# A change to a kernel

A Trainium2 kernel in raw Bass. Each change is traced through the code before it is run; then its result is given, and at the end why.

## The inputs

From the reference program:

~~~python
D_MODEL = 1024
BATCH = 1
SEQ = 512
DEPTH = 1
D_INNER = D_MODEL
M_WIDTH = D_INNER // 2
M_HEADS = 4
M_HEAD_DIM = M_WIDTH // M_HEADS
H_WIDTH = D_INNER - M_WIDTH
H_GROUPS = 8
HYENA_ORDER = 2
N_DIR = 2
CHUNK = 128
FILTER_EMB = 33
FILTER_HIDDEN = 64
N_SIN = 3
DECAY_TARGET = 1e-2
FAST_DECAY_PCT = 0.3
SLOW_DECAY_PCT = 1.5
D_FF = 4 * D_MODEL
N_GATE = 2 * N_DIR * M_HEADS
EPS = 1e-6
OFF_MQ = 0
OFF_MK = OFF_MQ + M_WIDTH
OFF_HV = OFF_MK + M_WIDTH
OFF_HX1 = OFF_HV + H_WIDTH
OFF_HX2 = OFF_HX1 + H_WIDTH
N_CONV = OFF_HX2 + H_WIDTH
OFF_MV = N_CONV
OFF_MO = OFF_MV + M_WIDTH
OFF_GATE = OFF_MO + M_WIDTH
N_IN = OFF_GATE + N_GATE
CHUNK_2 = 64
HEAD_DIM = 64
POOL_WINDOWS = (2, 4, 8, 16)
POOL_WIDTH = D_MODEL // 4
POOL_GROUP = POOL_WIDTH // len(POOL_WINDOWS)
DSA_WIDTH = 3 * D_MODEL // 8
DSA_HEADS = DSA_WIDTH // HEAD_DIM
FOX_WIDTH = 3 * D_MODEL // 8
FOX_HEADS = FOX_WIDTH // HEAD_DIM
MIX_WIDTH = POOL_WIDTH + DSA_WIDTH + FOX_WIDTH
IDX_HEADS = 8
IDX_DIM = 32
def setup_inputs(seed=0):
    out = dict(first_inputs(seed))
    for name, value in second_inputs(seed + 1).items():
        if name != "x":
            out[name + "_2"] = value
    return out
def setup_inputs(seed=0):
    import zlib
    import numpy as np
    out = dict(_drawn_inputs(seed))
    spreads = {}
    factors = {'norm_g_2': 8.0, 'pool_scale_2': 4.036, 'fox_bf_2': 2.813, 'final_g_2': 2.805}
    for name, (base, spread) in spreads.items():
        noise = np.random.default_rng([zlib.crc32(name.encode()), seed]).standard_normal(out[name].shape)
        drawn = base * np.exp(spread * noise) if base else spread * noise
        out[name] = __import__('jax').numpy.asarray(drawn.astype(out[name].dtype))
    for name, factor in factors.items():
        out[name] = (out[name] * factor).astype(out[name].dtype)
    return out
~~~

## The kernel

This version passes the check below. Parts that the changes do not touch are left out, as marked.

~~~python
from contextlib import ExitStack
import numpy as np
import concourse.bass as bass
from concourse import mybir
F32 = mybir.dt.float32
F32R = mybir.dt.float32r
ALU = mybir.AluOpType
ACT = mybir.ActivationFunctionType
AX_X = mybir.AxisListType.X
P = 128
S = 512
NT = S // P
# ... lines 13 to 22 left out
EMB, FHID = 33, 64
DFF = 4 * D
NFF = DFF // P
# ... lines 26 to 52 left out
def weight_groups():
    def ch(n0, cols):
        return [(("cv", n0 + j), "ch", P * j, P) for j in range(cols // P)]
    def tok(name, c0, n):
        return [((name, t), f"tok{t}", c0, n) for t in range(NT)]
    def many(name, cols, c0=0):
        return [((name, j), "ch", c0 + P * j, P) for j in range(cols // P)]
    return {
        "hv": ("w_in", 1024, 512, ch(8, 512)),
# ... lines 62 to 68 left out
        "out1": ("w_out", 512, 512, tok("mx01", 0, 512)),
        "index": ("w_in_2", OFF_IQ, 296, many("iq", IH * ID) + [(("ik", 0), "ch", 256, ID + IH)]),
# ... lines 71 to 82 left out
GROUPS = weight_groups()
GROUP_ORDER = ["hv", "hx1", "hx2", "mq", "mk", "mv", "mo", "out0", "out1", "index", "fq", "fk", "fg", "fv",
               "dq", "dk", "dv", "pool", "dg", "fin0", "fin1"]
K_ORDER = {"out0": (4, 5, 6, 7, 0, 1, 2, 3), "fin0": (0, 1, 6, 7, 2, 5, 3, 4)}
N_BEFORE = 9
UP = 4 * N_BEFORE
DOWN = UP + NFF
PIECE = {g: 4 * n + (2 * NFF if n >= N_BEFORE else 0) for n, g in enumerate(GROUP_ORDER)}
# ... lines 91 to 96 left out
def psum_order():
    def group(g):
        return [name for name, *_ in GROUPS[g][3]]
    def turned(lo, hi):
        return [("cvT", n) for n in range(lo, hi)]
    def norm(s):
        return [("nT", s, t, half) for t in range(NT) for half in range(2)]
    def spectrum(q):
        return [(c, q, f, odd) for f in range(NF) for c in "US" for odd in range(2)]
    def begin(h):
# ... lines 107 to 113 stand in the diff
    o += spectrum(0) + group("mk") + [("y", 0, t) for t in range(NT)] + [("gcol",), ("decay",), ("kt", 0)] + group("mv")
    o += begin(0) + spectrum(1) + [("kt", 1)] + group("mo") + [("y", 1, t) for t in range(NT)]
    o += begin(1) + [("kt", 2)] + end(0) + begin(2) + [("kt", 3)] + end(1)
    o += begin(3) + end(2) + [("yT", j) for j in range(MH, ND)] + end(3)
    o += group("out0") + [("yT", j) for j in range(MH)] + group("out1") + norm(1)
    o += [("ff1", f) for f in range(NFF)] + [("ff2", n) for n in range(2 * NT)]
    o += norm(2) + group("index") + group("fq") + [("iw", 0)]
    for i, g in enumerate(("fk", "fg", None), 1):
        o += [("ix", i, h) for h in range(IH)] + (group(g) if g else [])
    o += [("ff", 0)] + group("fv")
    for n, (kind, h) in enumerate(HEADS):
# ... lines 125 to 127 left out
        if n in BETWEEN:
            o += group(BETWEEN[n])
    o += [("mix_pool", j) for j in range(PW // P)] + [("mT", j) for j in (3, 4, 5)] + group("fin0")
# ... lines 131 to 133 left out
    o += [("mT", 2)] + group("fin1")
# ... lines 135 to 139 left out
def bank_table():
# ... lines 141 to 143 left out
    last = order.index(GROUPS["fin0"][3][0][0])
    held = [n % 8 for n in range(last, last + NT)]
    others = [b for b in range(8) if b not in held]
    for n, name in enumerate(order):
        b = n % 8 if n < last + NT else others[n % 4]
# ... lines 149 to 181 left out
def build_program(nc, a, out):
    BANK = bank_table()
    with ExitStack() as ctx:
# ... lines 185 to 195 left out
        fcol = sb("fcol", [FHID, 6])
# ... lines 197 to 253 left out
        filt_w4, window, window_b = at(0, 2 * S * 2, parts=FHID), at(16, NT, S), at(24, S)
        hidden = at(26, S, parts=FHID)
        taps_b = [at(28 + 2 * n, S) for n in range(2)]
        sin_arg, sin_turn = at(48, S, parts=FHID), at(50, S, parts=FHID)
        zT = at(52, S, parts=EMB)
        filt_w = [at(54, FHID, parts=EMB), at(54.25, FHID, parts=FHID), at(54.5, FHID, parts=FHID)]
        colrows, frows = at(55, P, parts=N_ROWS), at(55.5, FHID, parts=6)
# ... lines 261 to 285 left out
        gtok = {"f": at(58, NT, AW), "d": at(22, NT, AW)}
        otok = {"f": at(64, NT, AW), "d": at(46, NT, AW)}
        prob = [at(70 + 5 * n, 10 * P) for n in range(3)]
        probT = [at(85 + 5 * n, 10, P) for n in range(2)]
        nf_bc = [at(95 + 2 * n, S) for n in range(2)]
        f_f, f_a, f_n = (at(99 + 2 * n, S, parts=AH) for n in range(3))
        pvT, pgT = at(12, 2, S), at(16, 2, S)
        win = [at(28 + 2 * n, S) for n in range(3)] + [at(0, S)]
        inv_count = at(2, 2, S)
# ... lines 295 to 301 stand in the diff
                PIECE["fin1"]: beside(95, 104), PIECE["fin1"] + 1: beside(58, 64)}
        AHEAD = 4
        act_ahead = [[main_split[:, kb * 256:kb * 256 + S] for kb in (80 + 4 * f, 82 + 4 * f)] for f in range(AHEAD)]
        def act_parts(f):
            return act_ahead[f] if f < AHEAD else [v[:, (f - AHEAD) % ND, :] for v in (xh, xl)]
        ps = [ctx.enter_context(nc.psum_tensor(f"bank{n}", [P, 512], F32)) for n in range(8)]
        bank_full = [sem(f"bank_full{n}") for n in range(8)]
        bank_free = [sem(f"bank_free{n}") for n in range(8)]
        raw_loaded = [sem(f"raw_loaded{n}") for n in range(2)]
# ... lines 311 to 314 left out
        (ld_cols, ld_masks, ld_fcols, ld_filter, ld_filt_w4, ld_window, ld_dft, ld_rows, ld_gate, ld_fb, ld_mix_post,
         ld_mlp_post, ld_final, ld_pool, ld_count, stored) = (sem("ld_" + n) for n in (
             "cols masks fcols filter filt_w4 window dft rows gate fb mix_post mlp_post final pool count stored").split())
# ... lines 318 to 324 left out
        sin_arg_ready, hidden_ready, taps_ready = (sem(n) for n in "sin_arg_ready hidden_ready taps_ready".split())
# ... lines 326 to 350 left out
        def counts(n):
            if PIECE["out1"] <= n < DOWN or n >= PIECE["fin1"]:
# ... lines 353 to 355 left out
        def used(eng, n):
            if counts(n):
                eng.wait_ge(piece_used, counted[n])
            elif UP <= n < DOWN:
                full(eng, ("ff1", n - UP))
            elif DOWN <= n < DOWN + NFF:
                full(eng, ("ff2", 2 * NT - 1))
            else:
                g = [g for g in GROUP_ORDER if PIECE[g] <= n < PIECE[g] + 4][0]
                full(eng, GROUPS[g][3][-1][0])
        def place_free(eng, n):
            before = [m for m in range(n % 2, n, 2) if m not in SIDE]
            if n not in SIDE and before:
                used(eng, before[-1])
        def piece_shape(n):
            split = SIDE[n] if n in SIDE else [w[:, n % 2, :] for w in (wh, wl)]
            if UP <= n < DOWN + NFF:
                return raw[:, n // 2 % 2, n % 2 * D:(n % 2 + 1) * D], split
            cols = [GROUPS[g][2] for g in GROUP_ORDER if PIECE[g] <= n < PIECE[g] + 4][0]
            return (raw[:, n // 2 % 2, 0:4 * cols].rearrange("p (k c) -> p k c", k=4)[:, n % 2 * 2:n % 2 * 2 + 2, :],
                    [w[:, 0:2 * cols].rearrange("p (k c) -> p k c", k=2) for w in split])
        def low_part(eng, n):
            src, (hi, lo) = piece_shape(n)
            eng.wait_ge(high_ready, n + 1)
            eng.tensor_tensor(lo, src, hi.bitcast(F32), ALU.subtract).then_inc(split_ready, 1)
        XT_ORDER = [("nT", 0, t, half) for t in range(NT) for half in range(2)]
        XT_ORDER += [("yT", j) for j in (4, 5, 6, 7, 0, 1, 2, 3)]
        XT_ORDER += [("nT", s, t, half) for s in (1, 2) for t in range(NT) for half in range(2)]
        XT_ORDER += [("mix_pool", j) for j in range(PW // P)] + [("mT", j) for j in (3, 4, 5, 0, 1, 2)]
        XH = {name: n + 1 for n, name in enumerate(XT_ORDER)}
        XL = {name: n + 1 for n, name in enumerate(nm for nm in XT_ORDER if nm[0] in ("nT", "mix_pool"))}
# ... lines 387 to 395 left out
        NORMS = {0: (ROW_MIX_PRE, 0, xn_first), 1: (ROW_MLP_PRE, 2, xn_mlp), 2: (ROW_NORM2, 4, mixed)}
        x_tok = a["x"].rearrange("b (t p) d -> p (b t) d", p=P)
        out_tok = out.rearrange("b (t p) d -> p (b t) d", p=P)
        def vec(name, n):
            return a[name].rearrange("(r p) -> r p", p=P) if n else a[name]
        group_at = {g: n for n, g in enumerate(GROUP_ORDER)}
        block = ctx.enter_context(nc.Block())
        @block.sync
        def _(sp):
            def load_unit(u, parts):
                if u >= 2:
# ... lines 407 to 418 stand in the diff
                    for i in range(2):
                        k0, k1 = ks[4 * half + 2 * i:4 * half + 2 * i + 2]
                        parts.append((to[:, 2 * i:2 * i + 2, :], src[:, k0:k1 + 1:k1 - k0, :]))
                    load_unit(u, parts)
            sp.dma_start(masks[:, :, :], a["c_masks"].rearrange("m p n -> p m n")).then_inc(ld_masks, 16)
            for t in range(NT):
                sp.dma_start(x[:, t, :], x_tok[:, t, :]).then_inc(ld_x[t], 16)
            for name, row in (("norm_mix_pre", ROW_MIX_PRE), ("conv_b", ROW_CONV_B), ("norm_mlp_pre", ROW_MLP_PRE),
                              ("mlstm_norm_w", ROW_MLSTM_W), ("hyena_norm_w", ROW_HYENA_W), ("norm_g_2", ROW_NORM2),
                              ("pool_scale_2", ROW_POOL)):
                src = a[name] if name[-2:] != "_2" else a[name].rearrange("l n -> (l n)")
# ... lines 430 to 435 stand in the diff
            sp.dma_start(zT, a["c_z"]).then_inc(ld_filter, 16)
            for n in range(3):
# ... lines 438 to 444 stand in the diff
            for c in range(2):
                sp.dma_start(dft_in[:, c], a["c_dft_in"][c].rearrange("(t p) f -> p t f", p=P)).then_inc(ld_dft, 16)
            sp.dma_start(rows_c[:, :], a["c_rows"]).then_inc(ld_rows, 16)
            for kind in range(2):
                for d in range(2):
                    o = (2 * d + kind) * MH
                    sp.dma_start(gbias[d * MH:(d + 1) * MH, kind:kind + 1],
                                 a["b_gates"][o:o + MH].rearrange("(r o) -> r o", o=1)).then_inc(ld_rows, 16)
            sp.dma_start(fbias[:, :], a["fox_bf_2"].rearrange("l (r o) -> (l r) o", o=1)).then_inc(ld_rows, 16)
# ... lines 454 to 456 left out
            for g in GROUP_ORDER[1:7]:
                weights(g)
            weights("out0")
# ... lines 460 to 466 left out
            weights("out1")
# ... lines 468 to 480 left out
            weights("index")
            weights("fq")
# ... lines 483 to 489 left out
            for g in ("fk", "fg", "fv"):
                weights(g)
            full(sp, ("ix", NT - 1, IH - 1))
            sp.dma_start(inv_count, a["c_inv_count"].rearrange("(j p) s -> p j s", p=P)).then_inc(ld_count, 16)
            for g in GROUP_ORDER[group_at["dq"]:]:
                weights(g)
# ... lines 496 to 500 left out
        def _(pe):
            order = psum_order()
            at_tile = [0]
            def tile(name):
                assert order[at_tile[0]] == name, (order[at_tile[0]], name)
                at_tile[0] += 1
                b, k = BANK[name]
                if k:
                    pe.wait_ge(bank_free[b], k)
                return ps[b]
            def made(ins, name):
                ins.then_inc(bank_full[BANK[name][0]], 1)
# ... lines 513 to 517 left out
            def project(g, pieces=range(4)):
                ks = K_ORDER.get(g, range(ND))
                for i in pieces:
                    n = PIECE[g] + i
                    pe.wait_ge(split_ready, n + 1)
                    w = piece_shape(n)[1]
                    for name, kind, c0, cols in GROUPS[g][3]:
                        if i == 0:
                            tile(name)
                        bank = ps[BANK[name][0]]
                        for kk in range(2):
                            k = ks[2 * i + kk]
                            part = [v[:, kk, c0:c0 + cols] for v in w]
                            if kind == "ch":
                                o, left, right = bank[0:cols, :], part, (xh[:, k, :], xl[:, k, :])
                            else:
                                tok = slice(int(kind[3:]) * P, (int(kind[3:]) + 1) * P)
                                o, left, right = bank[:, 0:cols], (xh[:, k, tok], xl[:, k, tok]), part
                            mm = product(o, left, right, i + kk == 0, i == 3 and kk == 1)
                        if i == 3:
                            made(mm, name)
                    if i < 3:
                        mm.then_inc(piece_used, 1)
            def project_by_tile(g, between):
                names = [name for name, *_ in GROUPS[g][3]]
                for name in names:
                    tile(name)
                for t, name in enumerate(names):
                    tok = slice(t * P, (t + 1) * P)
                    for i in range(4):
                        n = PIECE[g] + i
                        pe.wait_ge(split_ready, n + 1)
                        w = piece_shape(n)[1]
                        for kk in range(2):
                            k = 2 * i + kk
                            mm = product(ps[BANK[name][0]][:, :], (xh[:, k, tok], xl[:, k, tok]), [v[:, kk, :] for v in w],
                                         k == 0, k == ND - 1)
# ... lines 555 to 577 stand in the diff
                        part = [v[:, kk, c0:c0 + width] for v in w]
                        mm = product(bank[0:width, cols], part, (xh[:, k, cols], xl[:, k, cols]), k == 0, k == ND - 1)
                    if tokens[0] and i == 3:
                        made(mm, name)
                if tokens[0] and i < 3:
                    mm.then_inc(piece_used, 1)
            def wait_x(names):
                for name in names:
                    if name in XL:
                        pe.wait_ge(xl_ready, XL[name])
                    else:
                        taken(pe, name)
            def project_part(g, i):
                wait_x([CHANNELS[g][k] for k in K_ORDER[g][2 * i:2 * i + 2]])
                project(g, [i])
            def turn_tiles(s, t):
                return [tile(("nT", s, t, half)) for half in range(2)]
            def turn_norm(s, t, tiles=None):
                pe.wait_ge(xn_ready, NT * s + t + 1)
                xn = NORMS[s][2]
                for half, o in enumerate(tiles or turn_tiles(s, t)):
                    for d in range(4):
                        mm = pe.transpose(o[:, d * P:(d + 1) * P], xn[:, t, (4 * half + d) * P:(4 * half + d + 1) * P], ident)
                    made(mm, ("nT", s, t, half))
# ... lines 602 to 623 stand in the diff
                mm = product(o[0:GF + ND2, :], (gate_wh[:, k, :], gate_wl[:, k, :]), (xh[:, k, :], xl[:, k, :]),
                             k == 0, k == ND - 1)
# ... lines 626 to 632 stand in the diff
                for t in range(NT):
                    for d in range(2):
                        j = 2 * d + q
                        made(pe.matmul(tile(("ft", q, t, d))[:, :], hidden[:, t * P:(t + 1) * P],
                                       filt_w4[:, j * HALF:(j + 1) * HALF], start=True, stop=True), ("ft", q, t, d))
            def transform(name, c, f, odd, source):
                o = tile(name)
                for t in (2 * odd, 2 * odd + 1):
                    mm = pe.matmul(o[:, :], dft_in[:, c, t, f * P:(f + 1) * P], source[:, t, :],
                                   start=(t == 2 * odd), stop=(t == 2 * odd + 1))
                made(mm, name)
# ... lines 644 to 650 left out
            def turn_conv(lo):
                for n in range(lo, lo + 4):
# ... lines 653 to 657 left out
                    made(mm, ("cvT", n))
            project("hx1")
            turn_conv(8)
            project("hx2")
            turn_conv(12)
            project("mq")
# ... lines 664 to 673 left out
            def back(q):
                pe.wait_ge(spec_ready, NF * (q + 1))
                for t in range(NT):
# ... lines 677 to 682 left out
                    made(mm, ("y", q, t))
            spectrum(0)
            project("mk")
# ... lines 686 to 692 left out
            made(mm, ("gcol",))
            pe.wait_ge(dblk_ready, 1)
            made(pe.matmul(tile(("decay",))[:, 0:ND2 * NT], ones8[:, :], dblk[:, :, :].rearrange("k r c -> k (r c)"),
                           start=True, stop=True), ("decay",))
            def turn_keys(h):
# ... lines 698 to 701 left out
                made(mm, ("kt", h))
            def head_begin(h):
                o = tile(("s", h))
                pe.wait_ge(q_ready, h + 1)
                for c in range(NT):
                    cs = slice(c * P, (c + 1) * P)
                    mm = pe.matmul(o[:, cs], kT[:, h, cs], qT[:, h, cs], start=True, stop=True)
                made(mm, ("s", h))
                for d in range(2):
# ... lines 711 to 714 left out
                    made(pe.matmul(o[:, :], ident, cut, start=False, stop=True), ("bc", h, d))
# ... lines 716 to 722 left out
                    made(mm, ("up", h, d))
            def head_end(h):
                for d in range(2):
# ... lines 726 to 731 left out
                    made(mm, ("in", h, d))
# ... lines 733 to 736 left out
                    for m in range(2):
# ... lines 738 to 742 left out
                        made(mm, ("nd", h, d, m))
            def turn_out(j):
# ... lines 745 to 755 left out
                made(mm, ("yT", j))
            turn_keys(0)
            project("mv")
# ... lines 759 to 761 left out
            project("mo")
# ... lines 763 to 782 left out
            project_by_tile("out1", lambda t: turn_earlier(1, t))
            first = [BANK[("ff1", f)] for f in range(8)]
            def up_part(j, cols):
                b = first[j % 8][0]
                w = [v.rearrange("p (k n) -> p k n", k=ND) for v in piece_shape(UP + j)[1]]
                for k in range(ND):
                    mm = product(ps[b][:, cols], [v[:, k, :] for v in w], (xh[:, k, cols], xl[:, k, cols]), k == 0, k == ND - 1)
                return mm
            def project_up(j, cols, tokens):
# ... lines 792 to 794 left out
                mm = up_part(j, cols)
                if tokens[0]:
                    mm.then_inc(bank_full[b], 1)
            project_renewed(1, project_up)
            at_tile[0] += NFF
            for j in range(4, 8):
# ... lines 801 to 803 left out
                up_part(j, slice(0, S)).then_inc(bank_full[b], 1)
            with pe.Fori(1, NFF // 8) as i:
                for j in range(8):
# ... lines 807 to 809 left out
                    up_part(8 + j, slice(0, S)).then_inc(bank_full[b], 1)
            down = [tile(("ff2", n)) for n in range(2 * NT)]
            def down_part(f, n):
                t, half = n // 2, n % 2
                w = piece_shape(DOWN + f)[1]
                tok = slice(t * P, (t + 1) * P)
# ... lines 816 to 818 left out
                pe.wait_ge(split_ready, DOWN + f + 1)
                pe.wait_ge(act_split, f + 1)
                if f < NFF - 4:
                    for n in range(2 * NT):
                        mm = down_part(f, n)
                    mm.then_inc(piece_used, 1)
            for n in range(2 * NT):
                for f in range(NFF - 4, NFF):
                    mm = down_part(f, n)
# ... lines 828 to 834 stand in the diff
            o = tile(("iw", 0))
            own = slice(ID, ID + IH)
            for t in range(NT):
                mm = pe.transpose(o[:, t * IH:(t + 1) * IH], iw_T[:, t * P:(t + 1) * P], ident[own, own])
            made(mm, ("iw", 0))
            for i, g in enumerate(("fk", "fg", None), 1):
                for h in range(IH):
                    o = tile(("ix", i, h))
                    r = ID * (h % 4)
                    made(pe.matmul(o[:, 0:(i + 1) * P], iqT[r:r + ID, h // 4, i * P:(i + 1) * P],
                                   ikT[r:r + ID, 0:(i + 1) * P], start=True, stop=True), ("ix", i, h))
                if g:
                    project(g)
# ... lines 848 to 851 left out
            made(mm, ("ff", 0))
            project("fv")
            def scores(kind, h):
                if kind == "f":
                    pe.wait_ge(nf_ready, 1)
                    made(pe.matmul(tile(("nF", h))[:, :], ident8[0:AH, h:h + 1].broadcast_to([AH, P]), f_n, start=True, stop=True), ("nF", h))
# ... lines 858 to 862 left out
                for i in range(NT):
# ... lines 864 to 868 left out
                    made(mm, (kind + "s", h, i))
            def values(n, kind, h):
                pr, pt = prob[n % 3], probT[n % 2]
                at0 = 0
                for i in range(NT):
# ... lines 874 to 877 left out
                    made(mm, (kind + "T", h, i))
# ... lines 879 to 890 left out
                made(mm, (kind + "o", h))
            for n, (kind, h) in enumerate(HEADS):
# ... lines 893 to 895 left out
                if n in BETWEEN:
                    project(BETWEEN[n])
            pe.wait_ge(ld_pool, 16 * 4)
            for j in range(PW // P):
                pe.wait_ge(win_ready, j + 1)
                made(pe.matmul(tile(("mix_pool", j))[:, :], pool_w[:, j, :], win[2 + j], start=True, stop=True),
                     ("mix_pool", j))
            def turn_heads(j):
# ... lines 904 to 908 left out
                made(mm, ("mT", j))
# ... lines 910 to 923 left out
        def _(ac):
# ... lines 925 to 938 left out
            def normed(s, t):
                _, n, xn = NORMS[s]
                ac.wait_ge(rstd_ready[n], t + 1)
                ac.activation(xn[:, t, :], x[:, t, :], ACT.Copy, scale=rstd[:, n, t:t + 1]).then_inc(xn_ready, 1)
            def take_norm(s, t):
                for half in range(2):
                    name = ("nT", s, t, half)
                    taken(ac, name)
                    v = turned[(XL[name] - 1) % 4].rearrange("p (d n) -> p d n", d=4)
                    ac.activation(xh[:, 4 * half:4 * half + 4, t * P:(t + 1) * P], v, ACT.Copy).then_inc(xh_ready, 1)
            def high(n):
                src, (hi, _) = piece_shape(n)
# ... lines 951 to 953 left out
            def highs(g, *pieces):
                for i in pieces:
                    high(PIECE[g] + i)
            def renew(s, product, after):
# ... lines 958 to 961 left out
                for t in range(NT):
# ... lines 963 to 965 left out
                    if t >= 2:
                        take_norm(s, t - 2)
# ... lines 968 to 972 left out
                take_norm(s, NT - 2)
                high(after + 1)
                take_norm(s, NT - 1)
            def sine(n):
                ac.wait_ge(sin_arg_ready, n + 1)
                ac.activation(hidden, sin_arg, ACT.Sin).then_inc(hidden_ready, 1)
# ... lines 979 to 993 left out
                q, j = (n - 8) // 4, n % 4
                full(ac, ("K", q if n < 12 else 1, 1, NF - 1, 1))
                free(ac.activation(sig[q][:, :, j * P:(j + 1) * P],
                                   full(ac, name)[:, :].rearrange("p (t c) -> p t c", t=NT), ACT.Copy), name)
            for t in range(NT + 1):
                if t < NT:
                    ac.wait_ge(ld_x[t], 16)
                    square_x(0, t)
                if t >= 1:
# ... lines 1003 to 1015 stand in the diff
            def take_even(o, name):
                free(ac.activation(o, full(ac, name)[:, :], ACT.Copy), name)
            def take_spectrum(q):
                for f in range(NF):
                    if q or f:
                        ac.wait_ge(wave_used, NF * q + f)
                    for c in range(2):
                        take_even(wave[c], ("US"[c], q, f, 0))
# ... lines 1024 to 1027 left out
            highs("hx1", 2, 3)
            highs("hx2", 0, 1)
# ... lines 1030 to 1036 left out
            highs("hx2", 2, 3)
            highs("mq", 0, 1)
# ... lines 1039 to 1047 left out
            highs("mq", 2, 3)
            highs("mk", 0, 1)
# ... lines 1050 to 1054 left out
            highs("mk", 2, 3)
            highs("mv", 0, 1)
# ... lines 1057 to 1108 left out
            highs("mv", 2, 3)
            highs("mo", 0, 1)
# ... lines 1111 to 1117 left out
            highs("mo", 2, 3)
            highs("out0", 0, 1)
# ... lines 1120 to 1140 left out
            highs("out0", 2)
            highs("out0", 3)
            take_out(2)
            take_out(3)
            highs("out1", 0, 1)
            for t in range(NT):
                square(1, 0, t, full(ac, ("mx00", t))[:, :])
            highs("out1", 2, 3)
# ... lines 1149 to 1161 left out
            with ac.Fori(1, NFF // 8 - 1) as i:
                for j in range(8):
                    relu_up(i, j)
                    src, (hi, _) = piece_shape(UP + j + 2 + 8)
                    ac.wait_ge(raw_loaded[(j + 2) // 2 % 2], 64 * i + 32 * ((UP + j + 2) // 4 + 1))
                    ac.activation(hi, src, ACT.Copy).then_inc(high_ready, 1)
            def act_part(f):
# ... lines 1169 to 1171 left out
                elif f >= AHEAD:
# ... lines 1173 to 1187 left out
            highs("index", 0, 1, 2, 3)
            renew(2, lambda t, half: ("ff2", 2 * t + half), PIECE["fq"])
# ... lines 1190 to 1205 left out
            def take(g):
                for name, kind, _, _ in GROUPS[g][3]:
# ... lines 1208 to 1211 left out
                    elif what in ("fk", "dk"):
                        i = ac.activation(qkT[what][:, j, :], o[:, :], ACT.Copy)
                    elif what in ("fv", "dv"):
                        i = ac.activation(vtok[what[0]][:, j, :], o[:, 0:AW], ACT.Copy)
                    elif what in ("fg", "dg"):
# ... lines 1217 to 1219 left out
                    elif what == "pv":
                        ac.wait_ge(sel_ready, NT - 1)
                        i = ac.activation(pvT[:, j, :], o[:, :], ACT.Copy)
                    elif what == "pg":
# ... lines 1224 to 1227 left out
            highs("fq", 2, 3)
            highs("fk", 0, 1)
            take("fq")
            relus(1)
            highs("fk", 2, 3)
            highs("fg", 0, 1)
            take("fk")
            relus(2)
            highs("fg", 2, 3)
            highs("fv", 0, 1)
# ... lines 1238 to 1242 left out
            highs("fv", 2, 3)
            highs("dq", 0, 1)
# ... lines 1245 to 1270 left out
            for n, (kind, h) in enumerate(HEADS):
# ... lines 1272 to 1276 left out
                if n in BETWEEN:
                    g = BETWEEN[n]
                    highs(g, 2, 3)
                    highs(GROUP_ORDER[group_at[g] + 1], 0, 1)
# ... lines 1281 to 1289 left out
            highs("fin0", 2)
            take_probs(len(HEADS) - 1, *HEADS[-1])
            highs("fin0", 3)
            take_heads(2)
            highs("fin1", 0, 1, 2, 3)
# ... lines 1295 to 1299 left out
        def _(ve):
            done = stepper(ve, dve_step)
            def take_norm(s, t):
                row = NORMS[s][0]
                for half in range(2):
                    name = ("nT", s, t, half)
                    n = XL[name] - 1
                    weight = scol(row + 4 * half, 4).rearrange("p (d o) -> p d o", o=1).broadcast_to([P, 4, P])
                    if n >= 4:
                        ve.wait_ge(xl_ready, n - 3)
                    free(ve.tensor_tensor(turned[n % 4].rearrange("p (d n) -> p d n", d=4),
                                          full(ve, name)[:, :].rearrange("p (d n) -> p d n", d=4), weight, ALU.mult), name)
            def split_norm(s, t):
                for half in range(2):
                    name = ("nT", s, t, half)
                    v = turned[(XL[name] - 1) % 4].rearrange("p (d n) -> p d n", d=4)
                    at_x = (slice(None), slice(4 * half, 4 * half + 4), slice(t * P, (t + 1) * P))
                    ve.wait_ge(xh_ready, XH[name])
                    ve.tensor_tensor(xl[at_x], v, xh[at_x].bitcast(F32), ALU.subtract).then_inc(xl_ready, 1)
            def lows(g, *pieces):
                for i in pieces:
                    low_part(ve, PIECE[g] + i)
# ... lines 1322 to 1328 left out
            def sine_arg(n):
                name = ("f", n)
                free(ve.tensor_scalar(sin_arg, full(ve, name)[0:FHID, :], fcol[:, n:n + 1], fcol[:, 3 + n:4 + n],
                                      ALU.add, ALU.mult), name)
                taken(ve, name)
                done(ve.tensor_scalar(sin_turn, sin_arg, 1.0 / (2 * np.pi), MAGIC, ALU.mult, ALU.add))
                done(ve.tensor_scalar(sin_turn, sin_turn, MAGIC, None, ALU.subtract))
                for part in (TWO_PI_HI, TWO_PI_LO):
                    done(ve.scalar_tensor_tensor(out=sin_arg, in0=sin_turn, scalar=-part, in1=sin_arg,
                                                 op0=ALU.mult, op1=ALU.add))
                ve.tensor_scalar(sin_arg, sin_arg, PI, -PI, ALU.min, ALU.max).then_inc(sin_arg_ready, 1)
            free(ve.tensor_copy(colv[:, :], full(ve, ("cols",))[:, 0:N_ROWS]), ("cols",))
            taken(ve, ("cols",))
            take_norm(0, 0)
            take_norm(0, 1)
            split_norm(0, 0)
# ... lines 1345 to 1364 stand in the diff
                    taken(ve, ("cv", n))
                    u, c = proj[:, n % 4, :], conv[n]
                    done(ve.scalar_tensor_tensor(out=c[:, 1:S], in0=u[:, 0:S - 1], scalar=scol(ROW_CONV_W + n),
                                                 in1=c[:, 1:S], op0=ALU.mult, op1=ALU.add))
                    ve.scalar_tensor_tensor(out=c[:, 0:S - 1], in0=u[:, 1:S], scalar=scol(ROW_CONV_W + 2 * NCT + n),
                                            in1=c[:, 0:S - 1], op0=ALU.mult, op1=ALU.add).then_inc(conv_ready, 1)
            short_conv(8)
            ve.wait_ge(ld_window, 32)
            n = 0
# ... lines 1374 to 1435 left out
            lows("hx1", 2, 3)
            lows("hx2", 0)
# ... lines 1438 to 1442 left out
            taken(ve, ("gate",))
# ... lines 1444 to 1448 left out
            lows("hx2", 1)
            short_conv(12)
            lows("hx2", 2)
# ... lines 1452 to 1456 left out
            for c in range(NT):
                cs = slice(c * P, (c + 1) * P)
                done(ve.tensor_tensor_scan(r_m[:, cs], r_e[:, cs], r_e[:, cs], m_start[:, c:c + 1], ALU.max, ALU.max))
                last = slice((c + 1) * P - 1, (c + 1) * P)
                done(ve.tensor_tensor(m_start[:, c + 1:c + 2], r_m[:, last], r_b[:, last], ALU.add))
            lows("hx2", 3)
            lows("mq", 0, 1)
# ... lines 1464 to 1473 left out
            lows("mq", 2)
# ... lines 1475 to 1483 left out
            lows("mq", 3)
            lows("mk", 0, 1)
            short_conv(0)
            products(0, 0)
            lows("mk", 2)
            products(0, 1)
            lows("mk", 3)
            combine(0, 0)
            combine(0, 1)
            lows("mv", 0, 1)
# ... lines 1494 to 1496 left out
            lows("mv", 2, 3)
            lows("mo", 0, 1)
# ... lines 1499 to 1573 left out
            lows("mo", 2)
            combine(1, 0)
            lows("mo", 3)
            combine(1, 1)
            lows("out0", 0, 1)
# ... lines 1579 to 1596 left out
            lows("out0", 2)
            mlstm_norm(3)
            split_out(2)
            lows("out0", 3)
            split_out(3)
            lows("out1", 0, 1)
            def weigh(s, t, half, name, count):
                cols = slice(half * 512, (half + 1) * 512)
                ve.wait_ge(sumsq_ready[2 * s - 1], count)
                free(ve.tensor_tensor(mixed[:, t, cols], full(ve, name)[:, :], row_bc[:, cols], ALU.mult), name)
            def add(s, t):
                for _, name, _ in products_of(s, t):
# ... lines 1609 to 1611 left out
                for half in range(2):
                    cols = slice(half * 512, (half + 1) * 512)
                    ve.scalar_tensor_tensor(out=x[:, t, cols], in0=mixed[:, t, cols], scalar=rstd[:, 2 * s - 1, t:t + 1],
                                            in1=x[:, t, cols], op0=ALU.mult, op1=ALU.add).then_inc(x_ready, 1)
            def renew(s, after):
# ... lines 1617 to 1620 left out
                for t in range(NT):
                    weigh(s, t, *products_of(s, t)[1])
                    add(s, t)
                    if t >= 2:
                        split_norm(s, t - 2)
                    if t + 1 < NT:
                        weigh_first(t + 1)
                    if t >= 1:
                        take_norm(s, t - 1)
                low_part(ve, after)
                split_norm(s, NT - 2)
                take_norm(s, NT - 1)
                low_part(ve, after + 1)
                split_norm(s, NT - 1)
# ... lines 1635 to 1641 left out
            lows("out1", 2, 3)
            low_part(ve, UP)
            low_part(ve, UP + 1)
            renew(1, UP + 2)
            for j in range(2, 8):
                low_part(ve, UP + j + 2)
# ... lines 1648 to 1656 left out
            for j in range(8):
                low_part(ve, DOWN - 8 + j + 2)
                if j >= 8 - AHEAD:
                    act_part(j - 8 + AHEAD)
            for f in range(NFF):
                if f + AHEAD < NFF:
                    act_part(f + AHEAD)
                if f + 2 < NFF:
                    low_part(ve, DOWN + f + 2)
            lows("index", 0, 1, 2, 3)
            ve.wait_ge(ld_mlp_post, 16)
            renew(2, PIECE["fq"])
# ... lines 1669 to 1672 left out
            for i in range(1, NT):
                w = (i + 1) * P
                sc = score[:, i - 1, 0:w]
                for h in range(IH):
# ... lines 1677 to 1681 left out
                    else:
                        ins = ve.scalar_tensor_tensor(out=sc, in0=r, scalar=iw[:, i, h:h + 1], in1=sc, op0=ALU.mult, op1=ALU.add)
# ... lines 1684 to 1760 left out
            ve.wait_ge(split_ready, PIECE["fin0"] + 2)
            lows("fin0", 2)
            outputs(len(HEADS) - 1, *HEADS[-1])
            lows("fin0", 3)
            split_heads(2)
            lows("fin1", 0, 1, 2, 3)
# ... lines 1767 to 1777 left out
        def _(po):
            done = stepper(po, pool_step)
            def root(o, i, n, ready):
                done(po.tensor_scalar(o, i, 1.0 / n, EPS, ALU.mult, ALU.add))
                po.tensor_tensor(o, o, minus_half[:, 0:o.shape[1]], ALU.pow).then_inc(ready, 1)
            def norm_root(s, t, count):
                po.wait_ge(sumsq_ready[s], count)
                r = rstd[:, s, t:t + 1]
                done(po.tensor_scalar(r, sumsq[:, s, 0, t:t + 1], sumsq[:, s, 1, t:t + 1], EPS, ALU.add, ALU.add))
                po.tensor_tensor(r, r, minus_half[:, 0:1], ALU.pow).then_inc(rstd_ready[s], 1)
            def renew_roots(s, count):
# ... lines 1789 to 1794 stand in the diff
            po.wait_ge(consts_set, 3)
            for t in range(NT):
                norm_root(0, t, 2 * t + 2)
            for w in (gate_wh, gate_wl):
                po.memset(w[:, :, ND2:GF].bitcast(F32), 0.0).then_inc(gate_w_ready, 1)
            po.wait_ge(ld_gate, 16)
            for kind in range(2):
                src = gate_w[:, :, :].rearrange("p k (d j c) -> p k d j c", d=2, j=2)[:, :, :, kind, :]
# ... lines 1803 to 1808 stand in the diff
                    taken(po, ("ft", q, t, 0))
                    taken(po, ("ft", q, t, 1))
                    f, b = tap_sum[q][:, t, :], taps_b[n % 2]
                    po.tensor_tensor(tap_dif[q][:, t, :], b, f, ALU.subtract)
                    po.tensor_tensor(f, f, b, ALU.add).then_inc(taps_ready, 1)
                    n += 1
            def mirror(q, f):
                n = NF * q + f
                um, sm = wave_minus[f]
# ... lines 1818 to 1880 left out
            renew_roots(1, lambda t: NT + t + 1)
            first = [BANK[("ff1", f)] for f in range(8)]
            for n in range(4):
                po.engine_nop().then_inc(act_ready, 1)
            with po.Fori(0, NFF // 8) as i:
                for j in range(8):
                    b, k = first[j]
                    po.wait_ge(bank_free[b], i + (k + 1))
                    r = relu[j % 4]
# ... lines 1890 to 1898 stand in the diff
                lows(g, 0, 1, 2, 3)
            lows("dg", 0, 1)
            def gate(kind):
                for n in range(AH):
                    taken(po, (kind + "o", n))
                    for t in range(NT):
                        taken(po, (kind + "g", t))
                    o = otok[kind][:, :, n * HD:(n + 1) * HD]
                    po.tensor_tensor(o, o, gtok[kind][:, :, n * HD:(n + 1) * HD], ALU.mult).then_inc(og_ready, 1)
# ... lines 1908 to 1922 left out
            lows("dg", 2, 3)
            lows("fin0", 0, 1)
            gate("f")
            gate("d")
# ... lines 1927 to 1941 left out
~~~

## The check

Each version is built for the chip and then run in the instruction-level simulator with its race detector on. The run must end, and the outputs must be finite and agree with the reference within bounds. A version can fail by a data race, a semaphore race, a deadlock, NaN or inf, wrong values, a read of memory that it has not written, or a refusal by the build. The simulator fills memory that was never written with NaN and refuses most reads of bytes that still belong to an earlier tile.

## Change 1, to the kernel above

~~~diff
--- before.py
+++ after.py
@@ -107,7 +107,7 @@
         return [("s", h)] + [(what, h, d) for d in range(2) for what in ("bc", "up")]
     def end(h):
         return [(what, h, d) + m for d in range(2) for what, m in (("in", ()), ("nd", (0,)), ("nd", (1,)))]
-    o = [("cols",)] + norm(0)[:4] + [("fcols",), ("f", 0)] + norm(0)[4:] + [("f", 1), ("gate",), ("f", 2)] + group("hv")
+    o = [("cols",)] + norm(0) + group("hv") + [("fcols",), ("f", 0), ("f", 1), ("gate",), ("f", 2)]
     o += [("ft", q, t, d) for q in range(2) for t in range(NT) for d in range(2)]
     o += [("K", q, c, f, odd) for q in range(2) for c in range(2) for f in range(NF) for odd in range(2)]
     o += group("hx1") + turned(8, 12) + group("hx2") + turned(12, 16) + group("mq") + turned(16, 20)
@@ -295,7 +295,8 @@
         pooled = [at(99 + 2 * n, S) for n in range(2)]
         def beside(*kbs):
             return [main_split[:, kb * 256:kb * 256 + 1024] for kb in kbs]
-        SIDE = {PIECE["out1"]: beside(32, 36), PIECE["out1"] + 1: beside(40, 44),
+        SIDE = {PIECE["hv"] + 2: beside(56, 60), PIECE["hv"] + 3: beside(64, 68),
+                PIECE["out1"]: beside(32, 36), PIECE["out1"] + 1: beside(40, 44),
                 UP: beside(64, 68), UP + 1: beside(72, 76),
                 DOWN + NFF - 4: beside(0, 4), DOWN + NFF - 3: beside(8, 12),
                 **{PIECE["index"] + i: beside(16 + 8 * i, 20 + 8 * i) for i in range(4)},
@@ -407,12 +408,12 @@
                     sp.wait_ge(split_ready, 2 * u - 2)
                 for to, source in parts:
                     sp.dma_start(to, source).then_inc(raw_loaded[u % 2], 16)
-            def weights(g):
+            def weights(g, halves=range(2)):
                 weight, c0, n, tiles = GROUPS[g]
                 src = a[weight] if weight[-2:] != "_2" else a[weight].rearrange("l k n -> (l k) n")
                 src = src.rearrange("(k p) n -> p k n", p=P)[:, :, c0:c0 + n]
                 ks = K_ORDER.get(g, range(ND))
-                for half in range(2):
+                for half in halves:
                     u = PIECE[g] // 2 + half
                     to = raw[:, u % 2, 0:4 * n].rearrange("p (k c) -> p k c", k=4)
                     parts = []
@@ -430,6 +431,7 @@
                 src = src.rearrange("(r p) -> r p", p=P)
                 sp.dma_start(colrows[row:row + src.shape[0], :], src).then_inc(ld_cols, 16)
             sp.dma_start(colrows[0:3 * NCT, :], a["conv_w"].rearrange("w (r p) -> (w r) p", p=P)).then_inc(ld_cols, 16)
+            weights("hv", [0])
             for n in range(3):
                 sp.dma_start(frows[n:n + 1, :], a[f"filt_b{n + 1}"].rearrange("(a n) -> a n", a=1)).then_inc(ld_fcols, 16)
             sp.dma_start(frows[3:6, :], a["filt_freq"]).then_inc(ld_fcols, 16)
@@ -438,7 +440,7 @@
                 sp.dma_start(filt_w[n], a[f"filt_w{n + 1}"]).then_inc(ld_filter, 16)
             sp.dma_start(gate_w[:, :, :], a["w_in"].rearrange("(k p) n -> p k n", p=P)[:, :, OFF_GATE:OFF_GATE + 16])\
               .then_inc(ld_gate, 16)
-            weights("hv")
+            weights("hv", [1])
             sp.dma_start(filt_w4, a["filt_w4"]).then_inc(ld_filt_w4, 16)
             sp.dma_start(window, a["c_window"].rearrange("(t p) c -> p t c", p=P)).then_inc(ld_window, 16)
             sp.dma_start(window_b, a["c_window_b"]).then_inc(ld_window, 16)
@@ -555,23 +557,22 @@
                         if i == 1:
                             between(t)
                     made(mm, name)
-            def project_renewed(s, pieces):
+            def project_renewed(s, pieces, tiles=()):
                 turn_norm(s, NT - 2)
                 last = turn_tiles(s, NT - 1)
+                for name in tiles:
+                    tile(name)
                 for tokens in (range(NT // 2), range(NT // 2, NT)):
                     wait_x([("nT", s, t, half) for t in tokens for half in range(2)])
                     for i in range(4):
                         if tokens[0] == 0 and i == 2:
                             turn_norm(s, NT - 1, last)
                         pieces(i, slice(tokens[0] * P, (tokens[-1] + 1) * P), tokens)
-            def project_index(i, cols, tokens):
-                g = "index"
+            def project_first(g, i, cols, tokens):
                 n = PIECE[g] + i
                 pe.wait_ge(split_ready, n + 1)
                 w = piece_shape(n)[1]
                 for name, kind, c0, width in GROUPS[g][3]:
-                    if i == 0 and tokens[0] == 0:
-                        tile(name)
                     bank = ps[BANK[name][0]]
                     for kk in range(2):
                         k = 2 * i + kk
@@ -602,22 +603,27 @@
             def turn_earlier(s, t):
                 if t >= 2:
                     turn_norm(s, t - 2)
-            def wait_norm(s):
-                wait_x([("nT", s, t, half) for t in range(NT) for half in range(2)])
             pe.wait_ge(ld_masks, 16)
             pe.wait_ge(ld_cols, 16 * 8)
             made(pe.transpose(tile(("cols",))[:, 0:N_ROWS], colrows, ident[0:N_ROWS, 0:N_ROWS]), ("cols",))
-            turn_norm(0, 0)
-            turn_norm(0, 1)
+            for t in range(NT - 1):
+                turn_norm(0, t)
+            last = turn_tiles(0, NT - 1)
+            for name, *_ in GROUPS["hv"][3]:
+                tile(name)
             pe.wait_ge(ld_fcols, 16 * 4)
             made(pe.transpose(tile(("fcols",))[0:FHID, 0:6], frows, ident[0:6, 0:6]), ("fcols",))
             pe.wait_ge(ld_filter, 16 * 4)
             made(pe.matmul(tile(("f", 0))[0:FHID, :], filt_w[0], zT, start=True, stop=True), ("f", 0))
-            turn_norm(0, 2)
-            turn_norm(0, 3)
-            pe.wait_ge(hidden_ready, 1)
-            made(pe.matmul(tile(("f", 1))[0:FHID, :], filt_w[1], hidden, start=True, stop=True), ("f", 1))
-            wait_norm(0)
+            for tokens in (range(NT // 2), range(NT // 2, NT)):
+                wait_x([("nT", 0, t, half) for t in tokens for half in range(2)])
+                for i in range(4):
+                    if tokens[0] == 0 and i == 2:
+                        turn_norm(0, NT - 1, last)
+                    project_first("hv", i, slice(tokens[0] * P, (tokens[-1] + 1) * P), tokens)
+                if tokens[0] == 0:
+                    pe.wait_ge(hidden_ready, 1)
+                    made(pe.matmul(tile(("f", 1))[0:FHID, :], filt_w[1], hidden, start=True, stop=True), ("f", 1))
             pe.wait_ge(gate_w_ready, 4)
             o = tile(("gate",))
             for k in range(ND):
@@ -626,7 +632,6 @@
             made(mm, ("gate",))
             pe.wait_ge(hidden_ready, 2)
             made(pe.matmul(tile(("f", 2))[0:FHID, :], filt_w[2], hidden, start=True, stop=True), ("f", 2))
-            project("hv")
             pe.wait_ge(hidden_ready, 3)
             pe.wait_ge(ld_filt_w4, 16)
             for q in range(2):
@@ -828,7 +833,7 @@
                 made(mm, ("ff2", n))
                 if n % 2 == 0:
                     turn_earlier(2, n // 2)
-            project_renewed(2, project_index)
+            project_renewed(2, lambda *args: project_first("index", *args), [name for name, *_ in GROUPS["index"][3]])
             project("fq")
             for n in (("iq", 0), ("iq", 1), ("ik", 0)):
                 taken(pe, n)
@@ -1003,13 +1008,15 @@
                     normed(0, t - 1)
             take_norm(0, 0)
             take_norm(0, 1)
+            highs("hv", 0)
+            take_norm(0, 2)
+            highs("hv", 1)
             sine(0)
-            take_norm(0, 2)
+            highs("hv", 2)
             take_norm(0, 3)
+            highs("hv", 3)
             sine(1)
-            highs("hv", 0, 1)
             sine(2)
-            highs("hv", 2, 3)
             highs("hx1", 0, 1)
             for n in range(8, 12):
                 conv_bias(n)
@@ -1345,20 +1352,18 @@
             split_norm(0, 1)
             free(ve.tensor_copy(fcol[:, :], full(ve, ("fcols",))[0:FHID, 0:6]), ("fcols",))
             taken(ve, ("fcols",))
+            take_norm(0, 2)
             sine_arg(0)
-            take_norm(0, 2)
+            split_norm(0, 2)
             take_norm(0, 3)
-            split_norm(0, 2)
             split_norm(0, 3)
             sine_arg(1)
-            lows("hv", 0, 1)
             ve.wait_ge(ld_rows, 16 * 6)
             ve.wait_ge(xn_ready, NT)
             o = full(ve, ("gate",))
             ve.tensor_scalar(r_i, o[0:ND2, :], gbias[:, 0:1], None, ALU.add)
             free(ve.tensor_scalar(r_f, o[GF:GF + ND2, :], gbias[:, 1:2], None, ALU.add), ("gate",))
             sine_arg(2)
-            lows("hv", 2, 3)
             lows("hx1", 0, 1)
             def short_conv(lo):
                 for n in range(lo, lo + 4):
@@ -1789,6 +1794,9 @@
                 for t in range(NT):
                     norm_root(2 * s - 1, t, count(t))
                     norm_root(2 * s, t, 2 * (t + 1))
+            def lows(g, *pieces):
+                for i in pieces:
+                    low_part(po, PIECE[g] + i)
             for tile, value in ((minus_half, -0.5), (one_col, 1.0), (ones8, 1.0)):
                 po.memset(tile[:, :], value).then_inc(consts_set, 1)
             po.memset(pool_w[:, :, :], 0.0).then_inc(pool_w_ready, 1)
@@ -1803,6 +1811,7 @@
                 hi, lo = (w[:, :, GF * kind:GF * kind + ND2].rearrange("p k (d c) -> p k d c", d=2) for w in (gate_wh, gate_wl))
                 done(po.tensor_copy(hi, src))
                 po.tensor_tensor(lo, src, hi.bitcast(F32), ALU.subtract).then_inc(gate_w_ready, 1)
+            lows("hv", 0, 1, 2, 3)
             n = 0
             for q in range(2):
                 for t in range(NT):
@@ -1890,9 +1899,6 @@
                     ins = po.tensor_tensor(act[:, bass.ds(8 * i + j, 1), :], r, r, ALU.mult)
                     ins.then_inc(act_ready, 1)
             renew_roots(2, lambda t: 2 * t + 2)
-            def lows(g, *pieces):
-                for i in pieces:
-                    low_part(po, PIECE[g] + i)
             po.wait_ge(split_ready, PIECE["fq"] + 2)
             lows("fq", 2, 3)
             for g in ("fk", "fg", "fv", "dq", "dk", "dv", "pool"):
~~~

### Trace

1. The hunks in order.
- psum_order: `norm(0)` becomes whole and first, then `group("hv")`, then fcols, f0, f1, gate, f2. This changes the PSUM bank of several tiles.
- SIDE: pieces 2 and 3 get main_split KB 56-64 and 64-72.
- `weights(g, halves)`: the hv load is split into unit 0 early and unit 1 at the old place.
- `project_renewed` gains `tiles`; `project_index` becomes `project_first`.
- PE start: turn_norm 0 to 2, tiles of t=3, hv tiles, fcols, f0, then a two-pass hv projection with f1 between; `project("hv")` and `wait_norm` go.
- PE: index is called through `project_first`.
- ACT: hv highs interleaved with take_norm and sines.
- DVE: `take_norm(0, 2)` before `sine_arg(0)`, split 2 moved, hv lows removed.
- Pool: `lows` is defined earlier and `lows("hv", 0, 1, 2, 3)` is added.

2. New bank numbers. `b = n % 8` holds for every tile before fin0. `norm(s)` yields 2 x 4 = 8 names; `group("hv")` is `ch(8, 512)`, 4 names.
- cols: n=0, bank 0.
- nT t=0: n=1,2, banks 1,2. t=1: n=3,4, banks 3,4. t=2: n=5,6, banks 5,6. t=3: n=7,8, banks 7,0.
- hv: n=9..12, banks 1,2,3,4.
- fcols: n=13, bank 5. f0: n=14, bank 6. f1: n=15, bank 7. gate: n=16, bank 0. f2: n=17, bank 1.
Before the change fcols was n=5 and f0 n=6, first users of banks 5 and 6, so neither had an earlier tile to wait for.

3. PE, first trips. `tile` asserts `order[at_tile[0]] == name`. The sequence cols, nT t=0..2, `turn_tiles(0, NT - 1)`, four hv names, fcols, f0, f1, gate, f2 matches the list, so the assert holds. `tile` then does `if k: pe.wait_ge(bank_free[b], k)`. The line forming k is left out, but k must count earlier users of the bank, since this wait is the only guard in `tile` against overwriting. Banks 1 to 7 have k=0 on their first use. nT(0,3,1) on bank 0 has k=1, met by the DVE copy of cols. Those waits can be met.

4. Are the hv tiles obtainable before fcols? Banks 1 to 4 need the DVE frees of nT t=0 and t=1. DVE issues `take_norm(0, 0)` and `take_norm(0, 1)`, each with `free(ve.tensor_tensor(...), name)`, ahead of the fcols copy. PE made all four source tiles already. These waits close at bank_free 1.

5. Is bank 5 obtainable for fcols? PE reaches `made(pe.transpose(tile(("fcols",))...` and needs bank_free[5] >= 1. The previous user of bank 5 is nT(0,2,0). Its release is the `free(...)` in DVE `take_norm(0, 2)`; ACT's `take_norm` only does `taken(ac, name)` and reads `turned`, so it frees no bank.

6. Where does DVE issue that release? The changed stream is:
`split_norm(0, 1)`
`free(ve.tensor_copy(fcol[:, :], full(ve, ("fcols",))[0:FHID, 0:6]), ("fcols",))`
`taken(ve, ("fcols",))`
`take_norm(0, 2)`
The copy waits for bank_full[5] to count fcols, the second tile made in that bank. The first increment comes from the transposes of nT(0,2,0); the second would come only from the fcols transpose. So DVE cannot pass the copy until PE has issued fcols, and PE cannot issue fcols until DVE has passed the copy and freed bank 5.

7. Can reordering or another engine open this? The Trainium skill describes the VectorE queue as strict FIFO; TensorE's window only pulls LDWEIGHTS ahead, and matmuls keep program order. Here both waits sit on the issuing streams, so a later DVE instruction cannot release bank 5. Does DVE even reach the copy? `split_norm(0, 1)` needs xh from ACT `take_norm(0, 0)` and `(0, 1)`, which precede every hv high and sine. It can get there, and stalling sooner would not free bank 5 either.

8. Could the `full` helper accept the earlier nT tile as fcols? Its body is left out. If it did, the copy would read the wrong tile; but the same helper separates reused banks in the passing code (for example each of the many "K" and "cv" tiles), so it must wait for the tile's own increment. The cycle stands.

9. Remaining places. The weight pieces: with 2 and 3 in SIDE, `place_free` for piece 4 finds `before = [0]` and for piece 5 `[1]`; `project_first` increments piece_used once each for i=0..2 on the second pass. That agrees with what `project` did, so the count is preserved.
The side places KB 56-72 lie beyond zT (52-54), filt_w (54-54.75), colrows (55-55.5) and frows (55.5-55.75). Other early occupants are in left-out lines.

10. Pool `lows("hv", ...)` waits high_ready >= 1..4, produced by ACT in order 0,1,2,3. Pool's gate weights come before it, so `gate_w_ready` reaches 4 without hv. DVE's `lows("hx1", 0, 1)` waits high_ready 5 and 6; high(4) on ACT is after piece 0's place is used, so after Pool's low of piece 0. One path that orders Pool's last hv increment of split_ready before DVE's first hx1 one goes through high(4) and high(5). Piece 3's split need not be finished when high(5) passes on piece 1's use. Piece_used 2 comes in PE's second token pass, though, and the first pass already waited split_ready >= 4, which closes this.

11. Index through `project_first`: `tiles` are taken after `last`, before the first pass, while earlier they were taken at i=0, also before `turn_norm(s, NT - 1, last)`. Order is unchanged.

12. Weighing: the cycle PE fcols -> bank_free[5] -> DVE `take_norm(0, 2)` -> DVE fcols copy -> PE fcols is certain on every schedule and is met within the first dozen or so PE tiles, before any hv product. Possible overlap at KB 56-72 is unseen and would rank behind it. The forecast is a deadlock.

Verdict before the run: it deadlocks (chance of passing: 4 in 100).

### Result

The version deadlocked.

~~~text
DeadlockException: Deadlock detected!
simulate(): machine quiescent with 22 timeline(s) still parked — deadlock:
  core 0 I-363: parked on SemWait { wait: SyncWait { sync_type: semaphore, id: 113, ant_name: Some("bank_free5"), wait_mode: sem_ge_imm, wait_value: Some(1), wait_reg: None }, receive_overhead_ns: 29 }
  core 0 I-5442: parked on SemWait { wait: SyncWait { sync_type: semaphore, id: 113, ant_name: Some("bank_free5"), wait_mode: sem_ge_imm, wait_value: Some(1), wait_reg: None }, receive_overhead_ns: 8 }
[cut]
~~~

## Trying a fix

Steps 5 and 6 found it: PE parks on bank_free5 >= 1 for fcols. I-5442 also wants 1, likely ACT's take_norm(0, 2). Placing fcols and f0 before hv cures this; it also moves f2 off cv8's bank, likely freed by ACT only after sine(2).

~~~diff
--- before.py
+++ after.py
@@ -108,5 +108,5 @@
     def end(h):
         return [(what, h, d) + m for d in range(2) for what, m in (("in", ()), ("nd", (0,)), ("nd", (1,)))]
-    o = [("cols",)] + norm(0) + group("hv") + [("fcols",), ("f", 0), ("f", 1), ("gate",), ("f", 2)]
+    o = [("cols",)] + norm(0) + [("fcols",), ("f", 0)] + group("hv") + [("f", 1), ("gate",), ("f", 2)]
     o += [("ft", q, t, d) for q in range(2) for t in range(NT) for d in range(2)]
     o += [("K", q, c, f, odd) for q in range(2) for c in range(2) for f in range(NF) for odd in range(2)]
@@ -610,10 +610,10 @@
                 turn_norm(0, t)
             last = turn_tiles(0, NT - 1)
-            for name, *_ in GROUPS["hv"][3]:
-                tile(name)
             pe.wait_ge(ld_fcols, 16 * 4)
             made(pe.transpose(tile(("fcols",))[0:FHID, 0:6], frows, ident[0:6, 0:6]), ("fcols",))
             pe.wait_ge(ld_filter, 16 * 4)
             made(pe.matmul(tile(("f", 0))[0:FHID, :], filt_w[0], zT, start=True, stop=True), ("f", 0))
+            for name, *_ in GROUPS["hv"][3]:
+                tile(name)
             for tokens in (range(NT // 2), range(NT // 2, NT)):
                 wait_x([("nT", 0, t, half) for t in tokens for half in range(2)])
~~~

fcols and f0 now reuse banks 1 and 2, released by take_norm(0, 0). The hv tiles take banks 3 to 6, whose last release follows the now reachable fcols copy. f2 reuses bank 1 after that copy, avoiding a wait on conv_bias. The tile total is unchanged, so banks from ft onward keep their numbers. The main remaining risk is an unprinted occupant of KB 56-72, which the new SIDE places would overwrite. Chance of passing: 76 in 100.

The patched version passed the check.

The pass confirms that the reordered tiles remove the bank 5 cycle, and the SIDE places at KB 56 to 72 hold in this check; the patched version was not run on a chip. It cures the fault and keeps the two-pass hv projection and early loads; `fcols` and `f0` already ran before hv's products, and the patch leaves that order as it was. Moving DVE's `take_norm(0, 2)` before the fcols copy would also break that cycle. The f2 part guesses at the left-out `conv_bias` and was not tested alone.

## Why change 1 failed

The deciding rule comes from the code: `tile` waits on PE's own stream for the bank's previous user, so the engine that frees that user must not first wait for the tile PE is holding back. Before the change `fcols` and `f0` had no previous user. `f2`, then n=13, followed `fcols` in bank 5, and hv came after it.

A second cycle was likely behind the first (not run). In the failing version f2 at n=17 is in bank 1 after `("cv", 8)`. ACT reaches `conv_bias(n)` only after `sine(2)`, which needs f2; the line that frees cv 8 is left out. With `fcols` at n=9, f2 follows it in bank 1, and DVE frees that tile early.

A chip would hang as well, since the Trainium skill's debugging page names unsatisfiable semaphore waits as a cause of hangs.

The trace in hindsight. The forecast was right. Steps 5 and 6 decided it, by the right cause, and they hold.

Steps 3 and 8 inferred the bodies of the k count and of `full`; the parked waits agree with k = 1 for bank 5, while the printed part of the message shows nothing of `full`. Step 10 rested on the left-out body of `high`. Its sentence that piece 3's split need not be finished when high(5) passes is false if `high` waits for the place as the step assumes, and the step's own last sentence takes it back: every `piece_used` increment for hv comes in PE's second pass, after the first pass waited for split_ready >= 4. Step 9 left the other users of KB 56-72 open; the patched version keeps those places and passes, which settles that doubt for the check.

The trace listed f2 in bank 1 but did not follow it, so the likely second cycle through `sine(2)` and cv 8 went unexamined.

To carry over. When a change reorders tiles over rotating PSUM banks, recompute each moved tile's bank and previous user. Then check that the engine freeing that user does so before it waits for the moved tile, directly or through another engine.
